# A change to a kernel

A Trainium2 kernel in raw Bass for eight cores. Each change is traced through the code before it is run; then its result is given, and at the end why.

## The inputs

From the reference program:

~~~python
D_MODEL = 1024
BATCH = 1
SEQ = 512
DEPTH = 2
Q_BLOCK = 128
SB_HEADS = 8
SB_HEAD_DIM = 64
MLA_HEADS = 8
MLA_NOPE_DIM = 64
MLA_ROPE_DIM = 32
MLA_V_DIM = 64
MLA_Q_RANK = 768
MLA_KV_RANK = 256
ROPE_THETA = 10000.0
CONV_WIDTH = D_MODEL
CONV_K = 3
D_FF = 2816
LN_EPS = 1e-5
RMS_EPS = 1e-6
DEEPNORM_ALPHA = (2 * DEPTH) ** 0.25
DEEPNORM_BETA = (8 * DEPTH) ** -0.25
N_EVEN = (DEPTH + 1) // 2
N_ODD = DEPTH // 2
SB_WIDTH = SB_HEADS * SB_HEAD_DIM
MLA_WIDTH = MLA_HEADS * MLA_V_DIM
MIX_IN_SPLITS = (SB_WIDTH, 2 * SB_WIDTH, 3 * SB_WIDTH,
                 3 * SB_WIDTH + MLA_Q_RANK, 3 * SB_WIDTH + MLA_Q_RANK + MLA_KV_RANK)
MIX_IN_WIDTH = 3 * SB_WIDTH + MLA_Q_RANK + MLA_KV_RANK + MLA_ROPE_DIM
kernel_name = "hybrid_stickbreak_mla_shortconv_macaron"
_drawn_inputs = setup_inputs
def setup_inputs(seed: int = 0) -> dict:
    key = jax.random.key(seed)
    ks = jax.random.split(key, 16)
    n = lambda k, shape: jax.random.normal(k, shape, jnp.float32)
    mix_out_in = SB_WIDTH + MLA_WIDTH
    return {
        "x": n(ks[0], (BATCH, SEQ, D_MODEL)),
        "ln_g": 1.0 + 0.02 * n(ks[1], (DEPTH, 3, D_MODEL)),
        "ln_b": 0.02 * n(ks[2], (DEPTH, 3, D_MODEL)),
        "ffn_w_gate": _dense(ks[3], (DEPTH, 2, D_MODEL, D_FF), D_MODEL),
        "ffn_w_up": _dense(ks[4], (DEPTH, 2, D_MODEL, D_FF), D_MODEL),
        "ffn_w_down": _dense(ks[5], (DEPTH, 2, D_FF, D_MODEL), D_FF, DEEPNORM_BETA),
        "mix_w_in": _dense(ks[6], (N_EVEN, D_MODEL, MIX_IN_WIDTH), D_MODEL),
        "mla_q_norm_g": 1.0 + 0.02 * n(ks[7], (N_EVEN, MLA_Q_RANK)),
        "mla_w_uq": _dense(ks[8], (N_EVEN, MLA_Q_RANK, MLA_HEADS * (MLA_NOPE_DIM + MLA_ROPE_DIM)), MLA_Q_RANK),
        "mla_kv_norm_g": 1.0 + 0.02 * n(ks[9], (N_EVEN, MLA_KV_RANK)),
        "mla_w_ukv": _dense(ks[10], (N_EVEN, MLA_KV_RANK, MLA_HEADS * (MLA_NOPE_DIM + MLA_V_DIM)), MLA_KV_RANK),
        "mix_w_out": _dense(ks[11], (N_EVEN, mix_out_in, D_MODEL), mix_out_in, DEEPNORM_BETA),
        "conv_w_in": _dense(ks[12], (N_ODD, D_MODEL, 3 * CONV_WIDTH), D_MODEL),
        "conv_w": _dense(ks[13], (N_ODD, CONV_K, CONV_WIDTH), CONV_K),
        "conv_w_out": _dense(ks[14], (N_ODD, CONV_WIDTH, D_MODEL), CONV_WIDTH, DEEPNORM_BETA),
    }
def setup_inputs(seed=0):
    import zlib
    import numpy as np
    out = dict(_drawn_inputs(seed))
    spreads = {}
    factors = {'mla_q_norm_g': 8.0, 'mla_kv_norm_g': 8.0}
    for name, (base, spread) in spreads.items():
        noise = np.random.default_rng([zlib.crc32(name.encode()), seed]).standard_normal(out[name].shape)
        drawn = base * np.exp(spread * noise) if base else spread * noise
        out[name] = __import__('jax').numpy.asarray(drawn.astype(out[name].dtype))
    for name, factor in factors.items():
        out[name] = (out[name] * factor).astype(out[name].dtype)
    return out
~~~

## The kernel

This version passes the check below. Parts that the changes do not touch are left out, as marked.

~~~python
from contextlib import ExitStack
import numpy as np
import concourse.bass as bass
from concourse import mybir
F32 = mybir.dt.float32
F32R = mybir.dt.float32r
ALU = mybir.AluOpType
ACT = mybir.ActivationFunctionType
AX = mybir.AxisListType
CORES = 8
P = 128
S = 512
D = 1024
F = 2816
KT = D // P
TT = S // P
FT = F // P
HALF = D // 2
OWN = S // CORES
# ... lines 20 to 24 left out
CHUNKS = F // CHUNK
ALPHA = 4.0 ** 0.25
OWN_STAGES = 5
GAIN_ROWS = 4 * OWN_STAGES
SPLIT_STAGE = 4
# ... lines 30 to 39 left out
KV_RANK = 256
KVK = KV_RANK // P
CKV = KV_RANK + ROPE
MLA_SCALE = float(MQ) ** -0.5
# ... lines 44 to 49 stand in the diff
U_GATE_UP, U_DOWN = 0, 2 * CHUNKS
U_CQ = 3 * CHUNKS
U_QSB = U_CQ + 4
U_CKV = U_QSB + 2
# ... lines 54 to 57 left out
U_OUT = U_VSB + 2
U_FFN2 = U_OUT + 4
U_FFN3 = U_FFN2 + 3 * CHUNKS
U_CONV = U_FFN3 + 3 * CHUNKS
U_COUT = U_CONV + 12
U_FFN4 = U_COUT + 4
# ... lines 64 to 111 left out
C_IDENT = 0
# ... lines 113 to 147 left out
def build_trunk(nc, x, stream, ln_first, ln_rows, q_norm_g, kv_norm_g, taps_in, consts, out):
    with ExitStack() as ctx:
        at = [16512]
        def place(name, shape, dt, offset=None):
            size = int(np.prod(shape[1:])) * 4
            if offset is None:
                offset = at[0]
                at[0] += size + -size % 32
            return nc.alloc_sbuf_tensor_at(name, shape, dt, offset=offset)
# ... lines 157 to 171 left out
        kvg = place("kvg", [P, KV_RANK], F32)
        taps = place("taps", [P, 3, KT], F32)
        gains = place("gains", [P, HALF], F32, cst_at + 4 * C_MIXER + 4 * UNIT)
        pick = place("pick", [P, 4, R], F32, cst_at + 4 * C_MIXER + 4 * UNIT + 2048)
# ... lines 176 to 182 stand in the diff
        half_neg = place("half_neg", [P, 1], F32)
        sq_sum = place("sq_sum", [P, 1 + TT], F32)
        mean_sq = place("mean_sq", [P, 1 + TT], F32)
        rms = place("rms", [P, 1 + TT], F32)
# ... lines 187 to 189 left out
        xT = place("xT", [P, TT, 2, KT, P], F32R)
        xn = place("xn", [P, TT, D], F32)
# ... lines 192 to 254 left out
        xo_own = place("xo_own", [P, KT, OWN], F32, left_at)
        mix_own = place("mix_own", [P, KT, OWN], F32, left_at + 4224)
        hT_own = [place(f"hT_own{n}", [P, 2, OWN], F32, left_at + 4224 + 512 * n) for n in range(2)]
# ... lines 258 to 260 left out
        ps = ctx.enter_context(nc.psum_tensor("ps", [P, 8, 512], F32))
        ps_flat = ps[:].rearrange("p b n -> p (b n)")
        ident = cst[:, C_IDENT:C_IDENT + P]
# ... lines 264 to 277 left out
        half_stats = sem("half_stats")
        stats_swapped = sem("stats_swapped")
        high_moved = sem("high_moved")
        out_stored = sem("out_stored")
# ... lines 282 to 285 left out
        unit_done = sem("unit_done")
        y_done = sem("y_done")
# ... lines 288 to 297 left out
        turned = sem("turned")
# ... lines 299 to 302 left out
        x_done = sem("x_done")
# ... lines 304 to 310 left out
        dve_step = sem("dve_step")
# ... lines 312 to 394 left out
        def blocks4(u):
            return raw[RAW_SLOT[u]][:].rearrange("p (b k n) -> p b k n", b=4, k=K4)
        def tile_of(u, f):
            return h[:, u + f, :] if u % 2 == 0 else h_up[:, f, :]
# ... lines 399 to 405 stand in the diff
        UKV_BANKS = (2, 3)
        KSB_BANKS, VSB_BANKS = (3, 7, 4, 5), (4, 5)
        MLA_S_BANKS, MLA_T_BANKS, MLA_PV_BANKS = (0, 1), (6, 7), (2, 3)
        SB_PV_BANKS = (0, 1)
        CONV_TURN_BANKS = ((3, 6), (7, 0))
        ROWS = {1: R, 2: R, 3: R, 4: OWN, 5: OWN}
        block = ctx.enter_context(nc.Block())
        @block.sync
        def _(sp):
            room = {U_OUT: done(U_UQ + 2), U_OUT + 1: (q_turned, 1), U_OUT + 3: (s_done, GROUP), U_FFN2: done(U_UKV), U_CQ + 3: (left_ready, 3), U_QSB: (left_ready, 7), U_CKV + 1: (left_ready, 11),
# ... lines 416 to 419 left out
            def load_unit(u):
                s = RAW_SLOT[u]
                before = [v for v in range(u) if RAW_SLOT[v] == s]
                if before:
                    v = before[-1]
                    sp.wait_ge(*(lo_done(v) if U_DOWN <= v < U_COUT and v not in GATE_UNITS else done(v)))
                elif s >= FREED0:
                    sp.wait_ge(*done(split_last((s - FREED0) // 2)))
                if u in room:
                    sp.wait_ge(*room[u])
                if u == UNITS - 1:
                    for cut, part in zip(FIRST_CUTS, last_in):
                        sp.dma_start(raw[s][:, cut], stream[u, :, cut]).then_inc(part, 16)
                else:
                    sp.dma_start(raw[s][:, 0:WIDTH[u]], stream[u, :, 0:WIDTH[u]]).then_inc(raw_full[s], 16)
            def load_x(t):
                sp.dma_start(xn[:, t, :], x[t * P:(t + 1) * P, :]).then_inc(x_in[t], 16)
            sp.dma_start(ident, consts[:, C_IDENT:C_IDENT + P]).then_inc(ident_in, 16)
            for half, (cut, part) in enumerate(zip(FIRST_CUTS, first_in)):
                for t in (2 * half, 2 * half + 1):
                    load_x(t)
                sp.dma_start(raw[0][:, cut], stream[0, :, cut]).then_inc(part, 16)
            load_unit(1)
            load_unit(2)
            sp.dma_start(cst[:, P:C_COLS], consts[:, P:C_COLS]).then_inc(consts_in, 16)
            sp.dma_start(taps[:], taps_in).then_inc(consts_in, 16)
            for u in range(SLOTS, UNITS):
                if u == U_DOWN + 2:
                    sp.wait_ge(product_done, products(U_DOWN - 1, D_P3))
                    for t in range(TT):
                        load_x(t)
                if u not in PRE_SPLIT:
# ... lines 452 to 462 stand in the diff
                pe.matmul(dst, left[0], right[0], start=first, stop=False, **more)
                pe.matmul(dst, left[0], right[1], start=False, stop=False, **more)
                return pe.matmul(dst, left[1], right[0], start=False, stop=last, **more)
            def own_product(bank, n, left, right, first, last):
                return product3(ps[0:R, bank, 0:n], left, right, first, last)
# ... lines 468 to 473 stand in the diff
                return raw[RAW_SLOT[u]][:].rearrange("p (k n) -> p k n", k=parts)
            def wait_unit(u):
                pe.wait_ge(*lo_done(u))
            def turn_tile(m, t):
                for kt in range(KT):
                    mm = pe.transpose(ps[:, 2 * t + kt // 4, (kt % 4) * P:(kt % 4 + 1) * P],
                                      xn[:, t, kt * P:(kt + 1) * P], ident)
                    if kt % 4 == 3:
                        mm.then_inc(turned, 1)
            def place_gains(k):
                pe.wait_ge(pick_ready, k)
                if k < SPLIT_STAGE:
# ... lines 486 to 492 left out
            def turn_own(k):
# ... lines 494 to 500 left out
                pe.wait_ge(x_done, TT + 2 * (k - 1) + 1)
# ... lines 502 to 504 left out
                mm.then_inc(turned, 1)
            def turn_second(k):
                pe.wait_ge(x_done, TT + 2 * (k - 1) + 2)
# ... lines 508 to 510 left out
                mm.then_inc(turned, 1)
            def open_units(k, u0, bank):
# ... lines 513 to 527 left out
                for kt in range(2, 4):
                    if k > 1 and kt == 3:
                        wait_unit(u0)
                    mm = own_product(bank, UNIT // 4, xo_left(kt), (hi[:, kt, :], lo[:, kt, :]), False, False)
                mm.then_inc(unit_done, 1)
# ... lines 533 to 535 left out
                for kt in range(4, 8):
                    if kt == 6:
                        wait_unit(u0 + 1)
                    mm = own_product(bank, UNIT // 4, xo_left(kt), (hi[:, kt - 4, :], lo[:, kt - 4, :]), False, kt == KT - 1)
# ... lines 540 to 550 stand in the diff
                turn_tile(t, t)
            def block_product(dst, hi, lo, block, first, last):
                for q in range(K4):
                    mm = product3(dst, (hi[:, q, :], lo[:, q, :]), (xb_hi[block][:, q, :], xb_lo[block][:, q, :]),
                                  first and q == 0, last and q == K4 - 1, skip_group_check=True)
                return mm
            def plain_quarter(u, f, k):
                bank = (1, 5)[u] + 2 * f
                dst = ps[:, bank, k * TOK:(k + 1) * TOK]
# ... lines 560 to 587 left out
            plain_quarter(0, 1, 1).then_inc(unit_done, 1)
# ... lines 589 to 593 left out
            mm.then_inc(unit_done, 1)
            def product4(u):
# ... lines 596 to 598 left out
                block_product(ps[:, product_banks(u)[2], 0:TOK], left7_hi[u % 2][:, H_A22, :, :],
                              a_lo[u % SLOTS][:, A22, :, :], "T4", False, True).then_inc(unit_done, 1)
# ... lines 601 to 626 left out
            for u in range(U_DOWN, U_CQ - 2):
# ... lines 628 to 637 left out
                mm.then_inc(unit_done, 1)
# ... lines 639 to 645 left out
            def finish_tile(t):
                for half in range(2):
                    for u in (U_CQ - 2, U_CQ - 1) if t else (U_CQ - 1,):
                        for f in range(2):
                            mm = project_down(u, t, half, f, False, u == U_CQ - 1 and f == 1)
                        if u == U_CQ - 2 and (t, half) == (TT - 1, 1):
                            mm.then_inc(unit_done, 1)
                    mm.then_inc(y_done, 1)
            def turn_next(t):
                pe.wait_ge(x_done, t + 1)
# ... lines 656 to 664 left out
            def rank_units(u0, n_units, left, between=None):
                kts = 2 * n_units
                for u in range(u0, u0 + n_units):
# ... lines 668 to 674 left out
                    mm.then_inc(unit_done, 1)
                    if between and u == u0 + 1:
                        between()
            def wide_units(u0, bank, left, between=None):
                for u in (u0, u0 + 1):
# ... lines 680 to 686 left out
                    mm.then_inc(unit_done, 1)
# ... lines 688 to 882 left out
            def out_unit(n):
# ... lines 884 to 886 left out
                for half in range(2):
# ... lines 888 to 892 left out
                    if n == 3:
                        mm.then_inc(y_done, 1)
                if n < 3:
                    mm.then_inc(unit_done, 1)
# ... lines 897 to 924 left out
            def keep_clock(n):
                for _ in range(n):
                    pe.matmul(ps[:, SPARE_BANK, 0:P], ident, ident, start=True, stop=True)
            def own_ffn(k, base, nth):
# ... lines 929 to 932 left out
                def gate_up(u, i, k0):
# ... lines 934 to 939 left out
                    mm.then_inc(unit_done, 1)
# ... lines 941 to 946 left out
                def down(i):
                    u, last = d[i], i == CHUNKS - 1
# ... lines 949 to 951 left out
                    for half in range(2):
# ... lines 953 to 958 left out
                        if last:
                            mm.then_inc(y_done, 1)
                    if not last:
                        mm.then_inc(unit_done, 1)
# ... lines 963 to 971 left out
            def last_ffn():
                a, b, d = ffn_units(U_FFN4)
                def gate_up(u, i, k0):
# ... lines 975 to 980 left out
                    mm.then_inc(unit_done, 1)
                def turn_hidden(i):
                    pe.wait_ge(ho_done, 2 * CHUNKS + i + 1)
                    for f in range(2):
                        mm = pe.transpose(ps[:, 2 + i % 2, f * OWN:(f + 1) * OWN],
                                          h_nat[i % 2][0:OWN, f * P:(f + 1) * P], ident[0:OWN, 0:OWN])
                    mm.then_inc(ho_turned, 1)
                def down(i):
                    last = i == CHUNKS - 1
                    if last:
                        w = raw[RAW_SLOT[d[i]]][:].rearrange("p (k n) -> p k n", k=2)
                    else:
                        w = wait_raw(d[i], 2)
                    pe.wait_ge(hT_ready, 2 * CHUNKS + i + 1)
                    for f in range(2):
                        if i == CHUNKS - 2 and f == 1:
                            turn_hidden(CHUNKS - 1)
                        if last:
                            pe.wait_ge(last_in[f], 16)
                        for half in range(2):
                            mm = own_half(half, Y_BANKS[5][half], HALF, hT_own[i % 2][:, f, :],
                                          w[:, f, half * HALF:(half + 1) * HALF], i == 0 and f == 0, last and f == 1)
                            if last and f == 1:
                                mm.then_inc(y_done, 1)
                    if last:
                        place_gains(5)
                    else:
                        mm.then_inc(unit_done, 1)
                for i in range(CHUNKS + 1):
                    if i < CHUNKS:
# ... lines 1011 to 1022 left out
                        down(i - 1)
            turn_own(1)
            own_ffn(2, U_FFN2, 0)
            turn_own(2)
            own_ffn(3, U_FFN3, 1)
# ... lines 1028 to 1040 stand in the diff
                pe.wait_ge(u_done, j + 1)
                for m in range(GROUP):
                    mm = pe.matmul(ps[:, CONV_TURN_BANKS[j][0], m * R:(m + 1) * R], u_nat[0:R, m * P:(m + 1) * P],
                                   halo_first, start=True, stop=True)
                mm.then_inc(ub_turned, 1)
            def turn_gate(j):
                pe.wait_ge(b_copied, j + 1)
                for c in range(2):
                    mm = pe.transpose(ps[:, CONV_TURN_BANKS[j][1], c * P:(c + 1) * P], b_nat[:, c * P:(c + 1) * P], ident)
                mm.then_inc(ub_turned, 1)
            def gate_units(u0):
                for u in (u0, u0 + 1):
# ... lines 1053 to 1058 left out
                    mm.then_inc(unit_done, 1)
# ... lines 1060 to 1085 left out
        def _(act):
            steps = [0]
            def step(inst):
                inst.then_inc(act_step, 1)
                steps[0] += 1
            def split_hi(u):
# ... lines 1092 to 1099 left out
                act.activation(split_places(u)[0][:, 0:WIDTH[u]], raw[s][:, 0:WIDTH[u]],
                               ACT.Copy).then_inc(hi_done(u)[0], 1)
            def turn_hi(m, t):
                for half in range(2):
                    act.wait_ge(turned, 2 * m + half + 1)
                    act.activation(xT[:, t, 0, 4 * half:4 * half + 4, :],
                                   ps[:, 2 * t + half, :].rearrange("p (k n) -> p k n", k=4),
                                   ACT.Copy).then_inc(xT_hi_done, 1)
            def turn_own_hi(k):
                act.wait_ge(turned_quarter, k)
                act.activation(xo_hi[:, 0:2, :], ps[:, Y_BANKS[k][0], 0:2 * R].rearrange("p (k n) -> p k n", k=2),
                               ACT.Copy).then_inc(x_hi_quarter, 1)
                act.wait_ge(turned, 4 * TT + 2 * (k - 1) + 1)
                act.activation(xo_hi[:, 2:4, :], ps[:, TURN_BANK, 0:2 * R].rearrange("p (k n) -> p k n", k=2),
                               ACT.Copy).then_inc(xT_hi_done, 1)
                act.wait_ge(turned, 4 * TT + 2 * (k - 1) + 2)
                act.activation(xo_hi[:, 4:8, :], ps[:, TURN_BANK + 1, 0:4 * R].rearrange("p (k n) -> p k n", k=4),
                               ACT.Copy).then_inc(xT_hi_done, 1)
# ... lines 1118 to 1130 stand in the diff
                if j >= 2:
                    act.wait_ge(*done(U_DOWN + j - 2))
                act.activation(left_hi[j % 2][:], h[:, 2 * j:2 * j + 2, :], ACT.Copy).then_inc(left_hi_done, 1)
            def first_block_hi(t, half):
                block = ("B11", "B21", "B12", "B22")[2 * (t // 2) + half]
                cut = slice(t % 2 * P, (t % 2 + 1) * P)
                act.wait_ge(turned, 2 * t + half + 1)
                act.activation(xb_hi[block][:, :, cut], ps[:, 2 * t + half, :].rearrange("p (k n) -> p k n", k=K4),
                               ACT.Copy).then_inc(xb_hi_done, 1)
            def first_block_copy(t, half):
                act.wait_ge(xb_ready, 2 * t + half + 1)
                block = ("B11", "B21")[half] if t < 2 else "T3"
                act.activation(xb_full[block][:, :, t % 2 * P:(t % 2 + 1) * P],
                               ps[:, 2 * t + half, :].rearrange("p (k n) -> p k n", k=K4),
                               ACT.Copy).then_inc(xb_copied, 1)
            def blocks_hi(u, dst, src, signal):
                act.activation(left7_hi[u % 2][:, dst, :, :], blocks4(u)[:, src, :, :], ACT.Copy).then_inc(signal, 1)
# ... lines 1148 to 1169 left out
            for n, block in enumerate(("T1", "T3", "T2", "T4")):
                act.wait_ge(t_made, n + 1)
                act.activation(xb_hi[block][:], xb_full[block][:], ACT.Copy).then_inc(xb_hi_done, 1)
# ... lines 1173 to 1176 left out
            def rest_high(u):
# ... lines 1178 to 1180 left out
                act.activation(left7_hi[u % 2][:, H_S1:H_S4 + 1, :, :], sums[u % 2][:], ACT.Copy).then_inc(w_hi_done, 1)
            def keep_part(u, f, k, n):
                act.wait_ge(product_done, products(u, n))
                act.activation(tile_of(u, f)[:, k * TOK:(k + 1) * TOK], ps[:, product_banks(u)[0], 0:TOK],
                               ACT.Copy).then_inc(part_kept, 1)
# ... lines 1186 to 1213 left out
            act.activation(sum_rules[:], cst[:, C_MIXER:C_MIXER + 5 * P], ACT.Copy, scale=-1.0).then_inc(rules_ready, 1)
            act.activation(penalty_r[:], cst[:, C_PEN:C_PEN + TT * R].rearrange("p (t q) -> p t q", t=TT),
                           ACT.Copy).then_inc(rules_ready, 1)
            act.wait_ge(ident_in, 16)
            act.activation(ident_r[:], ident, ACT.Copy).then_inc(rules_ready, 1)
# ... lines 1219 to 1236 left out
            act.activation(qsb_nat[0:R, :], ps[0:R, 2, :], ACT.Copy, scale=HD ** -0.5).then_inc(qsb_copied, 1)
            split_hi(U_UQ)
            act.wait_ge(cq_turned, 1)
            act.activation(cqT_hi[:], ps[:, 3, 0:QK * R].rearrange("p (k n) -> p k n", k=QK),
                           ACT.Copy).then_inc(cqT_hi_done, 1)
# ... lines 1242 to 1250 left out
            act.activation(q_nat[0:R, :, 0:HD], ps[0:R, 0, :].rearrange("p (h n) -> p h n", h=HEADS),
                           ACT.Copy).then_inc(qn_copied, 1)
            split_hi(U_UKV)
            act.wait_ge(ckv_turned, 1)
            act.activation(ckvT_hi[:], ps[:, 4:4 + KVK, :], ACT.Copy).then_inc(ckvT_hi_done, 1)
            act.activation(kT_mla[HD:MQ, :, :], ps[HD:MQ, 6, :].unsqueeze(1).broadcast_to([ROPE, HEADS, S]),
                           ACT.Copy).then_inc(kr_placed, 1)
            def keys_copy(m):
                act.wait_ge(ksb_done, m + 1)
                act.activation(kT_sb[:, m, :], ps[:, KSB_BANKS[m], :], ACT.Copy).then_inc(ksb_act, 1)
            def latent_keys_copy(m):
                act.wait_ge(kn_done, m + 1)
                for a in range(2):
                    act.activation(kT_mla[0:HD, 2 * m + a, :], ps[HD * a:HD * a + HD, UKV_BANKS[m % 2], :],
                                   ACT.Copy).then_inc(kn_act, 1)
            def latent_values_copy(t):
                act.wait_ge(mv_done, t + 1)
                act.activation(v_mla[:, t, :], ps[:, UKV_BANKS[t % 2], :], ACT.Copy).then_inc(mv_act, 1)
# ... lines 1269 to 1358 left out
            def own_ffn(k, base, nth):
                a, b, d = ffn_units(base)
                rows_n = ROWS[k]
                def hidden_hi(i):
                    act.wait_ge(ho_turned, CHUNKS * nth + i + 1)
                    act.activation(hT_hi[i % 2][:], ps[:, 2 + i % 2, 0:2 * rows_n].rearrange("p (f q) -> p f q", f=2),
                                   ACT.Copy).then_inc(hT_hi_done, 1)
# ... lines 1366 to 1385 left out
            for j in range(2):
# ... lines 1387 to 1389 left out
                if j == 0:
                    act.wait_ge(x_lo_quarter, 3)
                    act.activation(xb_own[:, 0:2, :],
                                   ps[:, Y_BANKS[3][0], 0:2 * R].rearrange("p (k n) -> p k n", k=2)[:, :, 0:OWN],
                                   ACT.Copy).then_inc(xb_copied_own, 1)
                    act.wait_ge(xT_ready, 2 * TT + 2 * (SPLIT_STAGE - 2) + 1)
                    act.activation(xb_own[:, 2:4, :],
                                   ps[:, TURN_BANK, 0:2 * R].rearrange("p (k n) -> p k n", k=2)[:, :, 0:OWN],
                                   ACT.Copy).then_inc(xb_copied_own, 1)
                    act.wait_ge(xT_ready, 2 * TT + 2 * (SPLIT_STAGE - 2) + 2)
                    act.activation(xb_own[:, 4:8, :],
                                   ps[:, TURN_BANK + 1, 0:4 * R].rearrange("p (k n) -> p k n", k=4)[:, :, 0:OWN],
                                   ACT.Copy).then_inc(xb_copied_own, 1)
# ... lines 1403 to 1405 left out
                act.activation(c_nat[0:R, :], ps[0:R, 0, :], ACT.Copy).then_inc(c_copied, 1)
# ... lines 1407 to 1412 left out
                act.activation(b_nat[:], ps[:, 2, 0:GATE], ACT.Copy).then_inc(b_copied, 1)
# ... lines 1414 to 1416 left out
            for i in range(CHUNKS):
                b = ffn_units(U_FFN4)[1]
                act.wait_ge(*done(b[i]))
                act.activation(g_nat[OWN:P, :], ps[0:OWN, i % 2, 0:CHUNK], ACT.Silu).then_inc(g_done, 1)
            swap_stats(5)
        @block.vector
        def _(dve):
            steps = [0]
            def step(inst):
                inst.then_inc(dve_step, 1)
                steps[0] += 1
            def settle():
                dve.wait_ge(dve_step, steps[0])
            def split_lo(u):
                if u >= U_COUT or u in GATE_UNITS:
                    return
                dve.wait_ge(*hi_done(u))
                cut = slice(0, WIDTH[u])
                hi, lo = split_places(u)
                dve.tensor_tensor(lo[:, cut], raw[RAW_SLOT[u]][:, cut], hi[:, cut],
                                  ALU.subtract).then_inc(lo_done(u)[0], 1)
# ... lines 1438 to 1464 left out
            def halves():
                return [slice(half * HALF, (half + 1) * HALF) for half in range(2)]
            def norm_stats(n, rows_n, t, banks, scale, stage):
                rows_ = slice(0, rows_n)
                y0 = 2 * t if stage == 0 else 2 * TT + 2 * (stage - 1)
                for half, cut in enumerate(halves()):
                    y = ps[rows_, banks[half], :]
                    dve.wait_ge(y_done, y0 + half + 1)
                    step(dve.scalar_tensor_tensor(xn[rows_, t, cut], xn[rows_, t, cut], ALPHA / scale, y,
                                                  ALU.mult, ALU.add))
# ... lines 1475 to 1481 stand in the diff
            def close_own(k, scale):
                rows_ = slice(0, ROWS[k])
                norm_stats(TT + k - 1, ROWS[k], 0, Y_BANKS[k], scale, k)
                for half, cut in enumerate(halves()):
                    dve.wait_ge(gains_placed, 4 * (k - 1) + half + 1)
                    step(dve.scalar_tensor_tensor(xn[rows_, 0, cut], xn[rows_, 0, cut], mean_var[rows_, 0:1],
                                                  ps[rows_, GAIN_BANKS[k][2 * half], :], ALU.subtract, ALU.mult))
                settle()
                dve.wait_ge(rstd_ready, TT + k)
                for half, c0, c1, signal in ((0, 0, 2 * P, x_quarter), (0, 2 * P, HALF, x_done), (1, 0, HALF, x_done)):
                    dve.wait_ge(gains_placed, 4 * (k - 1) + 2 + half + 1)
                    x_part = xn[rows_, 0, half * HALF + c0:half * HALF + c1]
                    dve.scalar_tensor_tensor(x_part, x_part, rstd[rows_, :], ps[rows_, GAIN_BANKS[k][2 * half + 1], c0:c1],
                                             ALU.mult, ALU.add).then_inc(signal, 1)
# ... lines 1496 to 1511 stand in the diff
                step(dve.scalar_tensor_tensor(xs, xs, mean_var[:, 0:1], ps[:, GAIN_BANKS[k][0], :], ALU.subtract,
                                              ALU.mult))
# ... lines 1514 to 1521 stand in the diff
                                  ALU.subtract).then_inc(left_ready, 1)
            def first_block_lo(t, half):
                block = ("B11", "B21", "B12", "B22")[2 * (t // 2) + half]
# ... lines 1525 to 1551 left out
            for t, cut in enumerate(halves_t):
                inst = dve.tensor_tensor(xb_full["T1"][:, :, cut], turned_block(2 + t, 0), xb_full["B11"][:, :, cut],
                                         ALU.subtract)
            inst.then_inc(t_made, 1)
            for t, cut in enumerate(halves_t):
                inst = dve.tensor_tensor(xb_full["T3"][:, :, cut], turned_block(2 + t, 1), xb_full["T3"][:, :, cut],
# ... lines 1558 to 1560 left out
            for t, cut in enumerate(halves_t):
                inst = dve.tensor_tensor(xb_full["T2"][:, :, cut], turned_block(2 + t, 1), xb_full["T1"][:, :, cut],
# ... lines 1563 to 1599 left out
            def corner11(u):
# ... lines 1601 to 1603 left out
                dve.tensor_tensor(c, c, product(u, 1), ALU.add).then_inc(corner_done, 1)
            def corner22(u):
                dve.wait_ge(part_kept, kept_parts(u, K_U4))
                dve.tensor_tensor(corner(u, 1, 1), corner(u, 0, 1), product(u, 2), ALU.add).then_inc(corner_done, 1)
            def corner12(u):
                dve.wait_ge(product_done, products(u, D_P3))
                c = corner(u, 0, 1)
                dve.tensor_tensor(c, c, product(u, 3), ALU.add).then_inc(corner_done, 1)
            def corner21(u):
                dve.wait_ge(*done(u))
                c = corner(u, 1, 0)
                dve.tensor_tensor(c, c, product(u, 2), ALU.add).then_inc(corner_done, 1)
            def gate_times_up(i, f):
                dve.wait_ge(silu_done, i + 1)
                dve.wait_ge(corner_done, corners(2 * i + 1, C_21))
                dve.tensor_tensor(h[:, 2 * i + f, :], h[:, 2 * i + f, :], h_up[:, f, :], ALU.mult).then_inc(h_done, 1)
# ... lines 1620 to 1625 left out
            dve.tensor_tensor(h[:, 0:2, :], h[:, 0:2, :], ps[:, 5:8:2, :], ALU.mult).then_inc(h_done, 2)
# ... lines 1627 to 1688 left out
            def root_mean(col, n_cols, width, scale):
                rows_ = slice(0, R if col == 0 else P)
# ... lines 1691 to 1714 left out
            def rotate(x1, x2, cos, sin, out1, out2, scratch, ready):
# ... lines 1716 to 1723 left out
                dve.tensor_tensor(out2, c, d, ALU.add).then_inc(ready, 1)
# ... lines 1725 to 1732 left out
            for t in range(TT):
                dve.scalar_tensor_tensor(ckv_nat[:, t, 0:KV_RANK], ps[:, 4 + t, 0:KV_RANK], rms[:, 1 + t:2 + t],
                                         kvg[:], ALU.mult, ALU.mult).then_inc(ckv_ready, 1)
# ... lines 1736 to 1761 left out
            def stick(g):
                z = ps[:, 4 * g:4 * g + 4, 0:GW]
                dve.wait_ge(log_ready, g + 1)
                dve.scalar_tensor_tensor(sticks[g][:], z, 0.0, sticks[g][:], ALU.max, ALU.add).then_inc(stick_ready, 1)
# ... lines 1766 to 1794 left out
            def mla_norm(n):
# ... lines 1796 to 1799 left out
                dve.tensor_scalar(p, p, p_sum[0:R, n:n + 1], None, ALU.mult).then_inc(p_ready, 1)
# ... lines 1801 to 1832 left out
            stick_low(0)
            values_copy(3)
            split_lo(U_OUT + 1)
            stick(1)
# ... lines 1837 to 1845 stand in the diff
                rows_n = ROWS[k]
                def hidden_lo(i):
                    dve.wait_ge(hT_hi_done, CHUNKS * nth + i + 1)
                    dve.tensor_tensor(hT_lo[i % 2][:], ps[:, 2 + i % 2, 0:2 * rows_n].rearrange("p (f q) -> p f q", f=2),
                                      hT_hi[i % 2][:], ALU.subtract).then_inc(hT_ready, 1)
                for i in range(CHUNKS):
                    if i >= 1:
                        hidden_lo(i - 1)
                    split_lo(a[i] + SLOTS)
                    dve.wait_ge(g_done, CHUNKS * nth + i + 1)
                    dve.tensor_tensor(h_nat[i % 2][0:rows_n, :], g_nat[0:rows_n, :],
                                      ps[0:rows_n, i % 2, CHUNK:2 * CHUNK], ALU.mult).then_inc(ho_done, 1)
# ... lines 1858 to 1868 left out
            def last_ffn():
# ... lines 1870 to 1873 left out
                for i in range(CHUNKS):
# ... lines 1875 to 1877 left out
                    dve.tensor_tensor(h_nat[i % 2][0:OWN, :], g_nat[OWN:P, :], ps[OWN:P, i % 2, 0:CHUNK],
                                      ALU.mult).then_inc(ho_done, 1)
# ... lines 1880 to 1889 left out
            def conv_half(j):
# ... lines 1891 to 1907 left out
                dve.tensor_tensor(mix_own[:, GROUP * j:GROUP * (j + 1), :].rearrange("p (h c) q -> p h c q", h=2),
                                  conv_acc[:].rearrange("p (h c) q -> p h c q", h=2), gate,
                                  ALU.mult).then_inc(mix_ready, 1)
            for j in range(2):
# ... lines 1912 to 1919 left out
                dve.tensor_tensor(u_nat[0:R, :], c_nat[0:R, :], ps[0:R, 1, :], ALU.mult).then_inc(u_done, 1)
# ... lines 1921 to 1929 left out
        def _(pool):
# ... lines 1931 to 1935 left out
            def pick_rows(k):
                if k > 1:
                    pool.wait_ge(gains_placed, 4 * (k - 1) if k <= SPLIT_STAGE else 4 * (SPLIT_STAGE - 1) + 2)
                if k < SPLIT_STAGE:
                    inst = pool.tensor_copy(pick[:], ident[:, 4 * (k - 1):4 * k].unsqueeze(2).broadcast_to([P, 4, R]))
                else:
                    rows_ = ident[0:GAIN_ROWS, 4 * (k - 1):4 * k]
# ... lines 1943 to 1945 left out
            def root(n, rows_n):
                pool.wait_ge(var_ready, n + 1)
                if n >= 1:
                    pool.wait_ge(x_done, n if n <= TT else TT + 2 * (n - TT))
# ... lines 1950 to 1955 left out
            for n, (rows_n, cols) in enumerate(((R, slice(0, 1)), (P, slice(1, 1 + TT)))):
                pool.wait_ge(mean_ready, n + 1)
                for c in range(cols.start, cols.stop):
                    inst = pool.tensor_tensor(rms[0:rows_n, c:c + 1], mean_sq[0:rows_n, c:c + 1], half_neg[0:rows_n, :],
                                              ALU.pow)
                inst.then_inc(rms_ready, 1)
                if n == 0:
                    pool.wait_ge(turned, 4 * TT)
# ... lines 1964 to 1972 left out
    place = core * OWN + np.concatenate([np.arange(OWN), np.arange(-HALO, 0), np.arange(OWN, S - HALO)])
    return place % S
def shape_constants(core):
    token, query = tokens(core), core * OWN + np.concatenate([np.arange(OWN), np.arange(-HALO, 0)])
    c = np.zeros((P, C_COLS), np.float32)
    row, col = np.arange(P)[:, None], np.arange(P)[None, :]
# ... lines 1979 to 1995 left out
def weight_stream(w):
# ... lines 1997 to 2004 left out
    def put_blocks(u, m):
        for b in range(4):
            block = m[HALF * (b % 2):HALF * (b % 2 + 1), P * (b // 2):P * (b // 2 + 1)]
            stream[u, :, b * HALF:(b + 1) * HALF] = block.reshape(K4, P, P).transpose(1, 0, 2).reshape(P, -1)
    for i in range(CHUNKS):
        cut = slice(i * CHUNK, (i + 1) * CHUNK)
        put_blocks(U_GATE_UP + 2 * i, gate[0, 0][:, cut])
        put_blocks(U_GATE_UP + 2 * i + 1, up[0, 0][:, cut])
        put(U_DOWN + i, down[0, 0][cut])
    for base, layer, n in ((U_FFN2, 0, 1), (U_FFN3, 1, 0), (U_FFN4, 1, 1)):
        a, b, d = ffn_units(base)
# ... lines 2016 to 2021 stand in the diff
    mix = w["mix_w_in"][0]
    put_all(U_QSB, mix[:, 0:SB_W], D // 2)
    put_all(U_KSB, mix[:, SB_W:2 * SB_W], D // 2)
    put_all(U_VSB, mix[:, 2 * SB_W:3 * SB_W], D // 2)
    put_all(U_CQ, mix[:, 3 * SB_W:3 * SB_W + Q_RANK], 2 * P)
    put_all(U_CKV, mix[:, 3 * SB_W + Q_RANK:], D // 2)
    uq = w["mla_w_uq"][0].reshape(Q_RANK, HEADS, MQ)
    uq = np.concatenate([uq[:, :, 0:HD].reshape(Q_RANK, -1), uq[:, :, HD:].reshape(Q_RANK, -1)], axis=1)
    put_all(U_UQ, uq, 2 * P)
    ukv = w["mla_w_ukv"][0].reshape(KV_RANK, HEADS, 2 * HD)
# ... lines 2032 to 2045 left out
def kernel(**inputs):
# ... lines 2047 to 2059 left out
    for core in range(CORES):
        own = {"x_tokens": np.ascontiguousarray(x[tokens(core)]),
# ... lines 2062 to 2070 left out
~~~

## The check

Each version is built for the chip and then run in the instruction-level simulator with its race detector on. The run must end, and the outputs must be finite and agree with the reference within bounds. A version can fail by a data race, a semaphore race, a deadlock, NaN or inf, wrong values, a read of memory that it has not written, or a refusal by the build. The simulator fills memory that was never written with NaN and refuses most reads of bytes that still belong to an earlier tile.

## Change 1, to the kernel above

~~~diff
--- before.py
+++ after.py
@@ -44,6 +44,7 @@
 GROUP = HEADS // 2
 GW = GROUP * R
 GATE = SB_W // 2
+PARTS = (slice(0, 2 * P), slice(2 * P, HALF))
 PAIR = 2
 PW = PAIR * R
 MASKED = -1e30
@@ -176,7 +177,7 @@
         pick_split = place("pick_split", [GAIN_ROWS, 2, P], F32, cst_at + 4 * C_MIXER + 4 * UNIT + 2048)
         gb_at = at[0]
         gb = place("gb", [P, 2, D], F32)
-        stats = place("stats", [P, 2, 6], F32)
+        stats = place("stats", [P, 4, 6], F32)
         mean_var = place("mean_var", [P, 2], F32)
         veps = place("veps", [P, 1], F32)
         rstd = place("rstd", [P, 1], F32)
@@ -399,7 +400,7 @@
         def words(u, parts):
             return [w[:, 0:WIDTH[u]].rearrange("p (k n) -> p k n", k=parts) for w in split_places(u)]
         OWN_FFNS = (U_FFN2, U_FFN3, U_FFN4)
-        Y_BANKS = {1: (2, 3), 2: (4, 5), 3: (4, 5), 4: (4, 4), 5: (4, 4)}
+        Y_BANKS = {1: (2, 3), 2: (4, 5), 3: (4, 5), 4: (4, 5), 5: (4, 4)}
         GAIN_BANKS = {1: (0, 1, 4, 5), 2: (0, 1, 2, 3), 3: (0, 1, 2, 3), 4: (0, 1), 5: (0, 1)}
         TURN_BANK = 6
         SPARE_BANK = 7
@@ -452,11 +453,12 @@
                     load_unit(u)
                 if u in LOAD_EARLY:
                     load_unit(LOAD_EARLY[u])
-            sp.wait_ge(x_done, TT + 2 * OWN_STAGES)
-            for half in range(2):
-                sp.dma_start(out[:, half * HALF:(half + 1) * HALF],
-                             xn[half * OWN:(half + 1) * OWN, 0, 0:HALF]).then_inc(out_stored, 16)
-            sp.wait_ge(out_stored, 32)
+            for n, cut in enumerate(PARTS):
+                sp.wait_ge(x_done, TT + 2 * (OWN_STAGES - 1) + n + 1)
+                for half in range(2):
+                    sp.dma_start(out[:, half * HALF + cut.start:half * HALF + cut.stop],
+                                 xn[half * OWN:(half + 1) * OWN, 0, cut]).then_inc(out_stored, 16)
+            sp.wait_ge(out_stored, 64)
         @block.tensor
         def _(pe):
             def product3(dst, left, right, first, last, **more):
@@ -468,6 +470,10 @@
             def own_half(half, bank, n, left, right, first, last):
                 rows_h = slice(half * OWN, (half + 1) * OWN)
                 return pe.matmul(ps[rows_h, bank, 0:n], left, right, start=first, stop=last,
+                                 tile_position=(0, half * OWN), skip_group_check=True)
+            def own_part(half, bank, cut, left, right, first, last):
+                rows_h = slice(half * OWN, (half + 1) * OWN)
+                return pe.matmul(ps[rows_h, bank, cut], left, right, start=first, stop=last,
                                  tile_position=(0, half * OWN), skip_group_check=True)
             def wait_raw(u, parts):
                 pe.wait_ge(raw_full[RAW_SLOT[u]], 16 * RAW_FILL[u])
@@ -540,11 +546,13 @@
                 mm.then_inc(unit_done, 1)
             def turn_split(k):
                 place_gains(k)
-                keep_clock(13)
-                pe.wait_ge(x_done, TT + 2 * k)
-                for kt in range(KT // 2):
-                    mm = pe.transpose(ps[:, TURN_BANK, kt * P:(kt + 1) * P], xn[:, 0, kt * P:(kt + 1) * P], ident)
-                mm.then_inc(turned, 2)
+                keep_clock(4)
+                for n in range(2):
+                    pe.wait_ge(x_done, TT + 2 * (k - 1) + n + 1)
+                    for c in range(2):
+                        col = (2 * n + c) * P
+                        mm = pe.transpose(ps[:, TURN_BANK + n, c * P:(c + 1) * P], xn[:, 0, col:col + P], ident)
+                    mm.then_inc(turned, 1)
             pe.wait_ge(ident_in, 16)
             def turn_first(t):
                 pe.wait_ge(x_in[t], 16)
@@ -1028,13 +1036,14 @@
             turn_own(3)
             def conv_out(u):
                 w, last = wait_raw(u, 2), u == U_FFN4 - 1
-                for k in range(2):
-                    kt = 2 * (u - U_COUT) + k
-                    for half in range(2):
-                        mm = own_half(half, Y_BANKS[4][half], HALF, mix_own[:, kt, :],
-                                      w[:, k, half * HALF:(half + 1) * HALF], kt == 0, kt == KT - 1)
-                        if kt == KT - 1:
-                            mm.then_inc(y_done, 1)
+                for n, cut in enumerate(PARTS):
+                    for k in range(2):
+                        kt = 2 * (u - U_COUT) + k
+                        for half in range(2):
+                            mm = own_part(half, Y_BANKS[4][n], cut, mix_own[:, kt, :],
+                                          w[:, k, half * HALF + cut.start:half * HALF + cut.stop], kt == 0, kt == KT - 1)
+                    if last:
+                        mm.then_inc(y_done, 1)
                 if not last:
                     mm.then_inc(unit_done, 1)
             def turn_u(j):
@@ -1118,13 +1127,14 @@
             def move_high():
                 act.activation(xn[OWN:P, 0, 0:HALF], xn[0:OWN, 0, HALF:D], ACT.Copy).then_inc(high_moved, 1)
             def swap_stats(k):
-                act.wait_ge(half_stats, k - SPLIT_STAGE + 1)
-                act.activation(stats[OWN:P, 1, :], stats[0:OWN, 0, :], ACT.Copy).then_inc(stats_swapped, 1)
+                own = 2 if k == SPLIT_STAGE else 1
+                act.wait_ge(half_stats, k - SPLIT_STAGE + 2)
+                act.activation(stats[OWN:P, own:2 * own, :], stats[0:OWN, 0:own, :], ACT.Copy).then_inc(stats_swapped, 1)
             def turn_split_copy(k):
-                act.wait_ge(turned, 4 * TT + 2 * k)
-                for half in range(2):
-                    act.activation(xo_own[:, 4 * half:4 * half + 4, :],
-                                   ps[:, TURN_BANK, :].rearrange("p (k h n) -> p h k n", k=4, h=2)[:, half, :, :],
+                for n in range(2):
+                    act.wait_ge(turned, 4 * TT + 2 * (k - 1) + n + 1)
+                    act.activation(xo_own[:, 4 * n:4 * n + 4, :],
+                                   ps[:, TURN_BANK + n, 0:2 * P].rearrange("p (k n) -> p k n", k=4),
                                    ACT.Copy).then_inc(xT_ready, 1)
             def left_high(j):
                 act.wait_ge(h_done, FT if j == 1 else 2 * j + 2)
@@ -1475,7 +1485,7 @@
                     settle()
                     step(dve.bn_stats(stats[rows_, half, :], xn[rows_, t, cut]))
                 settle()
-                step(dve.bn_aggr(mean_var[rows_, :], stats[rows_, :, :].rearrange("p a b -> p (a b)")))
+                step(dve.bn_aggr(mean_var[rows_, :], stats[rows_, 0:2, :].rearrange("p a b -> p (a b)")))
                 settle()
                 dve.tensor_scalar(veps[rows_, :], mean_var[rows_, 1:2], LN_EPS / scale ** 2, None,
                                   ALU.add).then_inc(var_ready, 1)
@@ -1496,16 +1506,20 @@
             def close_split(k, scale):
                 xs = xn[:, 0, 0:HALF]
                 placed = 4 * (SPLIT_STAGE - 1) + 2 * (k - SPLIT_STAGE)
-                dve.wait_ge(y_done, 2 * TT + 2 * k)
                 dve.wait_ge(high_moved, 1)
-                step(dve.scalar_tensor_tensor(xs, xs, ALPHA / scale, ps[:, Y_BANKS[k][0], :], ALU.mult, ALU.add))
-                settle()
-                dve.bn_stats(stats[:, 0, :], xs).then_inc(half_stats, 1)
-                dve.wait_ge(half_stats, k - SPLIT_STAGE + 1)
-                step(dve.tensor_copy(stats[0:OWN, 1, :], stats[OWN:P, 0, :]))
+                parts = PARTS if k == SPLIT_STAGE else (slice(0, HALF),)
+                for n, cut in enumerate(parts):
+                    dve.wait_ge(y_done, 2 * TT + 2 * k + n + 1 - len(parts))
+                    step(dve.scalar_tensor_tensor(xs[:, cut], xs[:, cut], ALPHA / scale, ps[:, Y_BANKS[k][n], cut],
+                                                  ALU.mult, ALU.add))
+                    settle()
+                    dve.bn_stats(stats[:, n, :], xs[:, cut]).then_inc(half_stats, 1)
+                own, both = len(parts), 2 * len(parts)
+                dve.wait_ge(half_stats, k - SPLIT_STAGE + 2)
+                step(dve.tensor_copy(stats[0:OWN, own:both, :], stats[OWN:P, 0:own, :]))
                 settle()
                 dve.wait_ge(stats_swapped, k - SPLIT_STAGE + 1)
-                step(dve.bn_aggr(mean_var[:], stats[:].rearrange("p a b -> p (a b)")))
+                step(dve.bn_aggr(mean_var[:], stats[:, 0:both, :].rearrange("p a b -> p (a b)")))
                 settle()
                 dve.tensor_scalar(veps[:], mean_var[:, 1:2], LN_EPS / scale ** 2, None, ALU.add).then_inc(var_ready, 1)
                 dve.wait_ge(gains_placed, placed + 1)
@@ -1514,8 +1528,9 @@
                 settle()
                 dve.wait_ge(rstd_ready, TT + k)
                 dve.wait_ge(gains_placed, placed + 2)
-                dve.scalar_tensor_tensor(xs, xs, rstd[:], ps[:, GAIN_BANKS[k][1], :], ALU.mult,
-                                         ALU.add).then_inc(x_done, 2)
+                for cut in PARTS:
+                    dve.scalar_tensor_tensor(xs[:, cut], xs[:, cut], rstd[:], ps[:, GAIN_BANKS[k][1], cut], ALU.mult,
+                                             ALU.add).then_inc(x_done, 1)
             def left_low(j):
                 dve.wait_ge(left_hi_done, j + 1)
                 dve.tensor_tensor(left_lo[j % 2][:], h[:, 2 * j:2 * j + 2, :], left_hi[j % 2][:],
@@ -1837,9 +1852,9 @@
             stick_low(1)
             split_lo(U_OUT + 2)
             split_lo(U_OUT + 3)
-            split_lo(U_FFN2)
             sb_mix_low(0)
             sb_mix_low(1)
+            split_lo(U_FFN2)
             close_own(1, 1.0)
             def own_ffn(k, base, nth):
                 a, b, d = ffn_units(base)
@@ -2016,6 +2031,8 @@
         for i in range(CHUNKS):
             cut = slice(i * CHUNK, (i + 1) * CHUNK)
             both = np.concatenate([gate[layer, n][:, cut], up[layer, n][:, cut]], axis=1)
+            if base == U_FFN4:
+                both = both.reshape(2, 2, 2, P, -1).transpose(1, 2, 0, 3, 4).reshape(D, -1)
             put(a[i], both[0:D // 2])
             put(b[i], both[D // 2:])
             put(d[i], down[layer, n][cut])
~~~

### Trace

1. The hunks, in order.
 - `PARTS` = (0:256, 256:512).
 - `stats` grows from [P,2,6] to [P,4,6].
 - `Y_BANKS[4]` becomes (4, 5).
 - The output store becomes four DMAs: `x_done` is waited on per part, `out_stored` to 64.
 - `own_part`: a column-sliced matmul helper on column tiles.
 - `turn_split`: `keep_clock(4)`, then two transposes into bank 6 and two into bank 7, with one `turned` increment per pair.
 - `conv_out`: part loop outermost, banks 4 and 5, `y_done` once per part.
 - `swap_stats`, `turn_split_copy`: new wait values, and a new order of `xo_own`.
 - `norm_stats`: `bn_aggr` on `stats[...,0:2,:]`.
 - `close_split`: sums and statistics per part, and two `x_done` increments of 1.
 - `split_lo(U_FFN2)` moves below `sb_mix_low(0)` and `sb_mix_low(1)`.
 - Host: the rows of the gate and up weights of `U_FFN4` are permuted.

2. Space. `place` pads to 32 bytes: 48 becomes 64 before, 96 stays 96 after, so 32 bytes are added per partition. The total cannot be formed from the printed lines, and the growth is small. Later offsets remain multiples of 32.

3. `conv_out` runs u = U_COUT..U_COUT+3, so kt = 0,1 first, 2,3 and 4,5 in the middle, 6,7 last. Part 0 writes `ps[rows_h, 4, 0:256]`, part 1 `ps[rows_h, 5, 256:512]`. Does a `start` wipe another group? By the Trainium skill's page on PSUM, `first_mm` clears the 2 KiB bank on the quadrants written. Half 0 writes quadrants 0-1, half 1 quadrants 2-3, and the parts lie in different banks. Each of the four groups therefore owns its zero region, opened once at kt == 0 and continued through kt == 7. The right operand is `half*HALF + cut.start : half*HALF + cut.stop`: 0:256, 512:768, then 256:512, 768:1024. Those are the columns `xn` holds after `move_high`.

4. Is bank 5 free at stage 4? Stage 3 used Y banks (4, 5); DVE read bank 5 in `norm_stats`, before the `x_done` of stage 3 that `turn_own(3)` waits for. The conv banks printed are 0, 1, 2, 3, 6 and 7; gains of stage 4 use 0 and 1. No printed user of bank 5 remains.

5. `y_done`. Tiles give 2*TT = 8, stages 1 to 3 give 6: 14. Stage 4 now increments at part 0 (15) and part 1 (16). `close_split(4)` waits for `2*TT + 2*k + n + 1 - len(parts)`: n=0 gives 15, n=1 gives 16. Does 15 cover both halves of part 0? The increment sits on half 1's last matmul, and the skill's TensorE page says matmuls complete in program order, so half 0 is done. DVE then reads bank 4 while PE may write bank 5: different banks, no collision. Stage 5 has one part: 8+10+1-1 = 18, the count after its two increments.

6. Statistics. At stage 4 the two `bn_stats` write rows 0 and 1, each counting `half_stats`, to 2. ACT and DVE wait for 4-4+2 = 2. ACT copies `stats[0:64,0:2]` to `stats[64:128,2:4]`; DVE copies `stats[64:128,0:2]` to `stats[0:64,2:4]`. Reads and writes use different bytes. `bn_aggr` on 0:4 follows `settle()` and `stats_swapped` 1, so all 24 words are written: four equal counts of 256, whose combination is the full-row mean and variance. At stage 5 one increment makes 3, waited for as 5-4+2 = 3; own = 1, both = 2, so stale rows 2 and 3 are not read. Could ACT's stage-5 write meet a stage-4 read? Stage-4 `bn_aggr` is settled before the later `half_stats`. Does `bn_stats` of part n see the sum? `settle()` stands between. Each later overwrite of the same columns of `xs` comes after the `half_stats` wait.

7. `norm_stats` reads rows 0:2, which stages 0 to 3 fill with half = 0 and 1. The merged view is 12 contiguous words. This closes.

8. `x_done`. After stage 3 it is 4+6 = 10. `close_split(4)` raises it to 11 and 12; `turn_split(4)` waits for 4+6+1 = 11 and then 12. Stage 5 gives 13 and 14; SP waits for 4+8+1 = 13 and 14. Each DVE increment is on the instruction that writes that part, and the ScalarE/VectorE queues are strict FIFO. PE or a DMA reading columns 0:256 while DVE writes 256:512 touches disjoint bytes. `out_stored` expects 4×16 = 64, the whole count, so no partial completion is accepted. Pool's `root` for n = 8 waits for `TT + 2*(n - TT)` = 12, both parts, before `rstd` can be rewritten.

9. Could PE overwrite gain bank 1 while DVE reads it for part 1? After the first transposes into bank 6, PE blocks on `x_done` 12 before anything else. The printed FFN4 gate and up work comes behind that wait. This closes.

10. `turned`. Before stage 4 it is 4*TT+6 = 22; the two increments make 23 and 24. ACT waits for `4*TT + 2*(k-1) + n + 1` = 23, 24. ACT reads bank 6 while PE writes bank 7: no shared bank.

11. Bank 7 is also `SPARE_BANK` and `CONV_TURN_BANKS[1][0]`. `keep_clock(4)` precedes the transposes on PE, whose PSUM writes land in issue order, and each transpose is fp32 and overwrites. The conv data of bank 7 feeds `mix_own`, which `conv_out` consumes; the old `keep_clock(13)` wrote that bank at the same place. Could a later `keep_clock` hit ACT's read of bank 7? The printed part of `last_ffn` has none, but lines 975-980 and 1011-1022 are left out. This is a residual risk.

12. Layout. Bank 6+n holds two 128-column transposes c. Viewed as k=4, n=64, the entry is 2c+half, so `xo_own[4n+2c+half]` holds model columns half*512 + (2n+c)*128. On the host, `reshape(2, 2, 2, P, -1)` has axes (half, n, c, row); `transpose(1, 2, 0, 3, 4)` gives (n, c, half, row), block 4n+2c+half. Check: block 1 is half 1, n=0, c=0: model rows 512:640; `xo_own[1]` is the second 64 columns of the first transpose, rows 64:128 of `xn`, the same model columns. Block 6 is n=1, c=1, half 0: 384:512 on both sides. The row count stays D, and the halves for `put(a[i])` and `put(b[i])` match `xo_own` 0:4 and 4:8. Gate and up columns are not moved, and other bases are untouched.

13. `xT_ready` still gets two increments at stage 4, each after four blocks of `xo_own`, so the count meanings 0:4 and 4:8 stay.

14. The moved `split_lo(U_FFN2)`. Does anything `sb_mix_low` needs wait for its `lo_done`? Its consumer is the FFN2 product after `turn_own(1)`; SP may wait for it before reusing the slot, for units after the mixer's. The stick-breaking mix needs units before U_OUT, and `split_lo(U_OUT + 3)` remains earlier, so the order of low splits is unchanged. It still precedes `close_own(1, 1.0)`, so whatever depended on it before x of stage 1 still finds it done. The bodies of `sb_mix_low` and ACT's order there are left out; no printed cycle appears.

15. Operands. Matmul outputs start at partitions 0 and 64 with 256 fp32 columns; transposes read 128×128 fp32 SBUF. DVE takes one PSUM tensor per instruction, and the two-input operations start at partition 0. ACT's [64, 2, 6] copy keeps the former start partitions. All are legal.

16. Nothing printed fails. The riskiest new access is the transposition into bank 7 with the re-ordered `xo_own`; `act.wait_ge(turned, 4 * TT + 2 * (k - 1) + n + 1)` and the host's `transpose(1, 2, 0, 3, 4)` close it. What remains is an unseen clock-keeping write to bank 7 or an unseen dependence of the moved split. The forecast is a pass.

Verdict before the run: it passes the check (chance of passing: 86 in 100).

### Result

The version passed the check.

## Why change 1 passed

A near version failed with a data race:

~~~text
PsumBankConflict: PSUM bank conflict (core 0): DVE READ(ps) and the earlier PE WRITE(ps) both use PSUM bank 4, partitions 0-31, and nothing orders them: the earlier instruction is PE instruction #4193 and engine DVE is only synchronized with PE instructions through #4190.
Prior Instruction I-5178 :  PE Matmult out=[dt.float32@ps_set+2304:[[4096, 64], [1, 256]]] in=[dt.float32@raw_more5_185_set+1280:[[2048, 128], [1, 256]], dt.float32@mix_own_172_set+448:[[512, 128], [1, 64]]] start_tensor_calc=False stop_tensor_calc=True tile_size=(128, 64) tile_position=(0, 0) 
[cut]
~~~

From that version to this one (the hunks that bear on the fault; 2 others are left out):

~~~diff
--- before.py
+++ after.py
@@ -401,5 +401,5 @@
             return [w[:, 0:WIDTH[u]].rearrange("p (k n) -> p k n", k=parts) for w in split_places(u)]
         OWN_FFNS = (U_FFN2, U_FFN3, U_FFN4)
-        Y_BANKS = {1: (2, 3), 2: (4, 5), 3: (4, 5), 4: (4, 4), 5: (4, 4)}
+        Y_BANKS = {1: (2, 3), 2: (4, 5), 3: (4, 5), 4: (4, 5), 5: (4, 4)}
         GAIN_BANKS = {1: (0, 1, 4, 5), 2: (0, 1, 2, 3), 3: (0, 1, 2, 3), 4: (0, 1), 5: (0, 1)}
         TURN_BANK = 6
@@ -476,11 +476,4 @@
                 return pe.matmul(ps[rows_h, bank, cut], left, right, start=first, stop=last,
                                  tile_position=(0, half * OWN), skip_group_check=True)
-            def close_parts(bank, lefts, rights):
-                for cut in PARTS:
-                    for n, (left, right) in enumerate(zip(lefts, rights)):
-                        for half in range(2):
-                            mm = own_part(half, bank, cut, left, right[:, half * HALF + cut.start:half * HALF + cut.stop],
-                                          False, n == len(lefts) - 1)
-                    mm.then_inc(y_done, 1)
             def wait_raw(u, parts):
                 pe.wait_ge(raw_full[RAW_SLOT[u]], 16 * RAW_FILL[u])
@@ -1044,14 +1036,15 @@
             turn_own(3)
             def conv_out(u):
-                w = wait_raw(u, 2)
-                if u == U_FFN4 - 1:
-                    close_parts(Y_BANKS[4][0], [mix_own[:, KT - 2 + k, :] for k in range(2)], [w[:, k, :] for k in range(2)])
-                    return
-                for k in range(2):
-                    kt = 2 * (u - U_COUT) + k
-                    for half in range(2):
-                        mm = own_half(half, Y_BANKS[4][half], HALF, mix_own[:, kt, :],
-                                      w[:, k, half * HALF:(half + 1) * HALF], kt == 0, False)
-                mm.then_inc(unit_done, 1)
+                w, last = wait_raw(u, 2), u == U_FFN4 - 1
+                for n, cut in enumerate(PARTS):
+                    for k in range(2):
+                        kt = 2 * (u - U_COUT) + k
+                        for half in range(2):
+                            mm = own_part(half, Y_BANKS[4][n], cut, mix_own[:, kt, :],
+                                          w[:, k, half * HALF + cut.start:half * HALF + cut.stop], kt == 0, kt == KT - 1)
+                    if last:
+                        mm.then_inc(y_done, 1)
+                if not last:
+                    mm.then_inc(unit_done, 1)
             def turn_u(j):
                 pe.wait_ge(u_done, j + 1)
@@ -1514,15 +1508,17 @@
                 placed = 4 * (SPLIT_STAGE - 1) + 2 * (k - SPLIT_STAGE)
                 dve.wait_ge(high_moved, 1)
-                for n, cut in enumerate(PARTS):
-                    dve.wait_ge(y_done, 2 * TT + 2 * (k - 1) + n + 1)
-                    step(dve.scalar_tensor_tensor(xs[:, cut], xs[:, cut], ALPHA / scale, ps[:, Y_BANKS[k][0], cut],
+                parts = PARTS if k == SPLIT_STAGE else (slice(0, HALF),)
+                for n, cut in enumerate(parts):
+                    dve.wait_ge(y_done, 2 * TT + 2 * k + n + 1 - len(parts))
+                    step(dve.scalar_tensor_tensor(xs[:, cut], xs[:, cut], ALPHA / scale, ps[:, Y_BANKS[k][n], cut],
                                                   ALU.mult, ALU.add))
                     settle()
                     dve.bn_stats(stats[:, n, :], xs[:, cut]).then_inc(half_stats, 1)
-                dve.wait_ge(half_stats, 2 * (k - SPLIT_STAGE) + 2)
-                step(dve.tensor_copy(stats[0:OWN, 2:4, :], stats[OWN:P, 0:2, :]))
+                own, both = len(parts), 2 * len(parts)
+                dve.wait_ge(half_stats, k - SPLIT_STAGE + 2)
+                step(dve.tensor_copy(stats[0:OWN, own:both, :], stats[OWN:P, 0:own, :]))
                 settle()
                 dve.wait_ge(stats_swapped, k - SPLIT_STAGE + 1)
-                step(dve.bn_aggr(mean_var[:], stats[:].rearrange("p a b -> p (a b)")))
+                step(dve.bn_aggr(mean_var[:], stats[:, 0:both, :].rearrange("p a b -> p (a b)")))
                 settle()
                 dve.tensor_scalar(veps[:], mean_var[:, 1:2], LN_EPS / scale ** 2, None, ALU.add).then_inc(var_ready, 1)
~~~

The easiest place to break is part 0 of stage 4. `close_split(4)` passes `y_done` 15 and DVE reads its sums while PE may still be multiplying part 1. The line that keeps this right is `4: (4, 5)` in `Y_BANKS`: part 0 lies in bank 4, part 1 in bank 5.

The near version had `4: (4, 4)`, and its `close_parts` ran both cuts through `Y_BANKS[4][0]`. Its DVE wait for part 0 was also 8+6+0+1 = 15. The message names a PE write at `ps_set+2304` = 4*512+256, so bank 4, columns 256:512; `mix_own_172_set+448` is 7*64, so kt = 7; `tile_position=(0, 0)` is half 0. That is part 1. It is PE instruction #4193, while DVE was synchronized only through #4190, likely the last matmul of part 0. The DVE reader is cut from the message; likely it is the `scalar_tensor_tensor` of part 0.

The rule that decides, from the message and the PSUM page alike, is that two engines on one bank and quadrant need an order even at disjoint columns. The page gives a hardware error for this on trn2; the near version on a chip is not run. The change's `conv_out`, with `Y_BANKS[4][n]` and one `y_done` per part, orders what shares a bank.

The trace in hindsight. The forecast was right. Step 5 decided it: "DVE then reads bank 4 while PE may write bank 5", with waits 15 and 16 recounted as 8+8+0+1-2 and 8+8+1+1-2. Step 4, on bank 5 being free, supports it. 

Step 11 rests on a left-out order between the conv reads of bank 7 and `conv_out`, and its "each transpose is fp32 and overwrites" has no skill-page line behind it. Step 14 rests on the unprinted bodies of `sb_mix_low`. The pass settles, for the simulator, the doubts about clock-keeping writes to bank 7 and about the moved split. A chip is not run.

To carry over. When a matmul result is split into column parts so that another engine can start on the first part early, check that the parts lie in different PSUM banks. Disjoint columns and a correct per-part semaphore count do not order the reader against the next part's writes to the same bank.
